# A change to a kernel

A Trainium2 kernel in Tile. Each change is traced through the code before it is run; then its result is given, and at the end why.

## The inputs

From the reference program:

~~~python
D_MODEL = 2048
BATCH = 1
SEQ = 256
DEPTH = 2
N_MIXERS = 2
EXPAND = 2
BRANCH = EXPAND * D_MODEL
HEAD = 64
R_HEADS = BRANCH // HEAD
LORA_DECAY = 96
LORA_ICLR = 96
SHIFT_COLS = 3 * BRANCH + 2 * LORA_DECAY + 2 * LORA_ICLR
R_IN_COLS = SHIFT_COLS + BRANCH
CHUNK = 128
G_GROUPS = 16
G_GROUP_W = BRANCH // G_GROUPS
N_RWKV = (DEPTH + 1) // 2
N_GMLP = DEPTH // 2
RMS_EPS = 1e-5
LN_EPS = 1e-5
GN_EPS = 64e-5
kernel_name = "bidir_rwkv7_sgu_interleaved"
_first_inputs = setup_inputs
_narrow_inputs = setup_inputs
~~~

The reference program's inputs, by name, type and shape:

~~~text
x: float32 [1, 256, 2048]
norm_g: float32 [2, 2048]
final_norm_g: float32 [2048]
rwkv_w_in: float32 [1, 2048, 16768]
rwkv_mu_prev: float32 [1, 12672]
rwkv_mu_next: float32 [1, 12672]
rwkv_w0: float32 [1, 2, 4096]
rwkv_w_up: float32 [1, 2, 96, 4096]
rwkv_a0: float32 [1, 2, 4096]
rwkv_a_up: float32 [1, 2, 96, 4096]
rwkv_k_k: float32 [1, 4096]
rwkv_k_a: float32 [1, 4096]
rwkv_r_k: float32 [1, 64, 64]
rwkv_ln_w: float32 [1, 4096]
rwkv_ln_b: float32 [1, 4096]
rwkv_w_out: float32 [1, 4096, 2048]
gmlp_w_in: float32 [1, 2048, 12288]
gmlp_ln_g: float32 [1, 4096]
gmlp_ln_b: float32 [1, 4096]
gmlp_w_s: float32 [1, 16, 128, 128]
gmlp_b_s: float32 [1, 16, 128]
gmlp_w_out: float32 [1, 4096, 2048]
~~~

## The kernel

This version passes the check below.

~~~python
import math
from collections import deque
from contextlib import ExitStack
from functools import partial
import concourse.bass as bass
import concourse.tile as tile
from concourse import mybir
from concourse.masks import make_identity
F32 = mybir.dt.float32
F32R = mybir.dt.float32r
AF = mybir.ActivationFunctionType
ALU = mybir.AluOpType
PSUM = bass.MemoryType.PSUM
DRAM = bass.MemoryType.DRAM
RMS_EPS = 1e-5
LN_EPS = 1e-5
GN_EPS = 64e-5
def trunk(tc, x, norm_g, final_norm_g, w_in, mu_prev, mu_next, w0, w_up, a0, a_up, k_k, k_a, r_k,
          ln_w, ln_b, w_out, g_w_in, g_ln_g, g_ln_b, g_w_s, g_b_s, g_w_out, out):
    nc = tc.nc
    V, S, G, PE = nc.vector, nc.scalar, nc.gpsimd, nc.tensor
    P = 128
    T = x.shape[1]
    D = x.shape[2]
    KT = D // P
    E = w_out.shape[1]
    NCT = E // P
    NB = NCT // 2
    LR = w_up.shape[2]
    SHIFT = mu_prev.shape[1]
    C = 64
    NC = T // C
    TT = T // P
    assert T == 256
    x2 = x[0]
    w_in, w_out, g_w_in, g_w_out = w_in[0], w_out[0], g_w_in[0], g_w_out[0]
    cE = -0.5 * math.exp(-0.5)
    top = ExitStack()
    cp = top.enter_context(tc.tile_pool(name="cp", bufs=1))
    zp = top.enter_context(tc.tile_pool(name="zp", bufs=1))
    dp = top.enter_context(tc.tile_pool(name="dp", bufs=1, space=DRAM))
    wp = top.enter_context(tc.tile_pool(name="wp", bufs=3))
    raw_pools = [wp]
    RAW = 1024
    PERIOD, CT, TSUB, TBT, TEO = 76.0, 11.0, 50.0, 36.0, 1.2
    TUP = 43.0
    psm = top.enter_context(tc.tile_pool(name="psm", bufs=1, space=PSUM))
    def sm(name, tag="pg", bufs=2):
        return psm.tile([P, 512], F32, tag=tag, name=name, bufs=bufs)
    n0 = ExitStack()
    n0p = n0.enter_context(tc.tile_pool(name="n0", bufs=1))
    xv = x2.rearrange("(t p) d -> p t d", p=P)
    xt = [n0p.tile([P, D], F32, name=f"xt{tt}") for tt in range(TT)]
    for d0 in range(0, D, D // 2):
        for tt in range(TT):
            nc.sync.dma_start(xt[tt][:, d0:d0 + D // 2], xv[:, tt, d0:d0 + D // 2])
    ident = cp.tile([P, P], F32, name="ident")
    make_identity(nc, ident)
    halfpow = cp.tile([P, 8], F32, name="halfpow")
    G.memset(halfpow, -0.5)
    bones = cp.tile([P, 2], F32, name="bones")
    G.memset(bones, 0.0)
    G.memset(bones[0:64, 0:1], 1.0)
    G.memset(bones[64:128, 1:2], 1.0)
    ones2 = cp.tile([P, 2, 64], F32, name="ones2")
    G.memset(ones2, 0.0)
    G.memset(ones2[0:64, 0], 1.0)
    G.memset(ones2[64:128, 1], 1.0)
    def rms(ssq, name, pool, eng):
        n = ssq.shape[1]
        rstd = pool.tile([P, n], F32, name=name)
        eng.tensor_scalar(ssq, ssq, 1.0 / D, RMS_EPS, ALU.mult, ALU.add)
        G.tensor_tensor(rstd, ssq, halfpow[:, :n], ALU.pow)
        return rstd
    def square_sums(src, d0, part, pool, name):
        for tt in range(TT):
            junk = pool.tile([P, 512], F32, tag="junk", name=f"junk_{name}{d0}_{tt}", bufs=1)
            S.activation(junk, src[tt], AF.Square, accum_out=part[:, tt, d0 // 512:d0 // 512 + 1])
    def total(part, name, pool):
        ssq = pool.tile([P, part.shape[1]], F32, name=name)
        V.tensor_reduce(ssq, part, mybir.AxisListType.X, ALU.add)
        return ssq
    part0 = n0p.tile([P, TT, 2], F32, name="part0")
    for i in range(2):
        for tt in range(TT):
            junk = n0p.tile([P, D // 2], F32, tag="junk", name=f"junk_n0{i}_{tt}")
            S.activation(junk, xt[tt][:, i * (D // 2):(i + 1) * (D // 2)], AF.Square, accum_out=part0[:, tt, i:i + 1])
    ssq0 = n0p.tile([P, TT], F32, name="ssq0")
    G.tensor_tensor(ssq0, part0[:, :, 0], part0[:, :, 1], ALU.add)
    rstd0 = rms(ssq0, "rstd0", n0p, G)
    def rows(ap):
        return ap.rearrange("(r p) -> r p", p=P)
    n3 = 3 * NCT
    plist = [("ng", rows(norm_g.rearrange("i d -> (i d)"))),
             ("mp", rows(mu_prev[0, 0:n3 * P])), ("mn", rows(mu_next[0, 0:n3 * P])),
             ("w0", rows(w0[0].rearrange("d e -> (d e)"))), ("a0", rows(a0[0].rearrange("d e -> (d e)"))),
             ("kk", rows(k_k[0])), ("ka", rows(k_a[0])), ("rk", rows(r_k[0].rearrange("h n -> (h n)"))),
             ("lnw", rows(ln_w[0])), ("lnb", rows(ln_b[0]))]
    ncols = sum(a.shape[0] for _, a in plist)
    pc = cp.tile([P, ncols], F32, name="pc")
    col = {}
    o = 0
    with tc.tile_pool(name="pr", bufs=6) as pr:
        groups, cur, n = [], [], 0
        for name, a in plist:
            if n + a.shape[0] > P:
                groups.append(cur)
                cur, n = [], 0
            cur.append((name, a))
            n += a.shape[0]
        groups.append(cur)
        for gi, grp in enumerate(groups):
            n = sum(a.shape[0] for _, a in grp)
            st = pr.tile([P, P], F32, tag="st", name=f"st{gi}")
            r0 = 0
            for name, a in grp:
                nc.sync.dma_start(st[r0:r0 + a.shape[0], :], a)
                col[name] = pc[:, o + r0:o + r0 + a.shape[0]]
                r0 += a.shape[0]
            pt = sm(f"pt{gi}")
            PE.transpose(pt[:, :n], st[:n, :], ident[:n, :n])
            V.tensor_copy(pc[:, o:o + n], pt[:, :n])
            o += n
        lst = pr.tile([8, LR], F32, name="lst")
        nc.sync.dma_start(lst[0:4, :], mu_prev[0, n3 * P:SHIFT].rearrange("(r p) -> r p", p=LR))
        nc.sync.dma_start(lst[4:8, :], mu_next[0, n3 * P:SHIFT].rearrange("(r p) -> r p", p=LR))
        pt = sm("ptl")
        PE.transpose(pt[:LR, :8], lst, ident[:8, :8])
        lmu = cp.tile([LR, 8], F32, name="lmu")
        V.tensor_copy(lmu, pt[:LR, :8])
    def times(name, m):
        V.tensor_scalar(col[name], col[name], m, None, ALU.mult)
        return col[name]
    def one_minus(name, a, b, p):
        t = cp.tile([p, a.shape[1]], F32, name=name)
        V.tensor_tensor(t, a, b, ALU.add)
        V.tensor_scalar(t, t, -1.0, 1.0, ALU.mult, ALU.add)
        return t
    c0 = one_minus("c0", col["mp"], col["mn"], P)
    lc0 = one_minus("lc0", lmu[:, 0:4], lmu[:, 4:8], LR)
    hw0, ha0 = [[t[:, d * NCT:(d + 1) * NCT] for d in range(2)] for t in (times("w0", 0.5), times("a0", 0.5))]
    nkkc = times("kk", -1.0)
    kah = times("ka", 0.5)
    kab = cp.tile([P, NCT], F32, name="kab")
    V.tensor_scalar(kab, kah, -1.0, 1.0, ALU.mult, ALU.add)
    oT0 = dp.tile([E, T], F32, name="oT0")
    queue, ready = deque(), deque()
    def raw_tile(name):
        raw_pools.append(raw_pools.pop(0))
        return raw_pools[0].tile([P, RAW], F32, tag="raw", name=f"raw_{name}", bufs=2)
    def want(src, a, b, name):
        queue.append((src, a, b, name))
    def convert(src, a, b, name):
        rows_ = src[0].shape[0] if isinstance(src, list) else P
        def three(t):
            return t[:rows_, :a * b].rearrange("p (a b) -> p a b", b=b)
        raw = three(raw_tile(name))
        if isinstance(src, list):
            n = a // len(src)
            for i, s in enumerate(src):
                nc.sync.dma_start(raw[:, i * n:(i + 1) * n], s)
        else:
            nc.sync.dma_start(raw, src)
        hi = three(wp.tile([P, RAW], F32R, tag="whi", name=f"whi_{name}"))
        lo = three(wp.tile([P, RAW], F32R, tag="wlo", name=f"wlo_{name}"))
        S.copy(hi, raw)
        V.tensor_tensor(lo, raw, hi.bitcast(F32), ALU.subtract)
        return a, hi, lo
    def fetch():
        while queue and len(ready) < 3:
            ready.append(convert(*queue.popleft()))
        return ready.popleft()
    def mm3(acc, a, b, first, last):
        PE.matmul(acc, a[0], b[0], start=first, stop=False, skip_group_check=True)
        PE.matmul(acc, a[0], b[1], start=False, stop=False, skip_group_check=True)
        PE.matmul(acc, a[1], b[0], start=False, stop=last, skip_group_check=True)
    def run(steps):
        for _ in steps:
            pass
    def want_cols(w, c_off, b, name):
        a = min(KT, 1 << int(math.log2(RAW // b)))
        wv = w.rearrange("(k p) c -> p k c", p=P)
        for k0 in range(0, KT, a):
            want(wv[:, k0:k0 + a, c_off:c_off + b], a, b, f"{name}{k0}")
    def project(width, accs, zT):
        m = width // len(accs)
        k = 0
        while k < KT:
            n, hi, lo = fetch()
            for j in range(n):
                for i, acc in enumerate(accs):
                    cs = slice(i * m, (i + 1) * m)
                    mm3(acc, (hi[:, j, cs], lo[:, j, cs]), (zT[0][:, k], zT[1][:, k]),
                        k == 0 and i % 2 == 0, k == KT - 1)
                k += 1
                yield
    def acc_pair(name):
        return sm(name, "acc").rearrange("p (i t) -> p i t", i=2)
    zT = (zp.tile([P, KT, T], F32R, tag="zh", name="zh"), zp.tile([P, KT, T], F32R, tag="zl", name="zl"))
    def split_tile(z, k, ps, gcol):
        S.activation(z[0][:, k], ps, AF.Identity, scale=gcol[:, k:k + 1])
        V.scalar_tensor_tensor(z[1][:, k], ps, gcol[:, k:k + 1], z[0][:, k].bitcast(F32), ALU.mult, ALU.subtract)
    for k in range(KT):
        if k % 4 == 0:
            cs = slice(k * P, (k + 4) * P)
            V.tensor_scalar(xt[0][:, cs], xt[0][:, cs], rstd0[:, 0:1], None, ALU.mult)
            S.mul(xt[1][:, cs], xt[1][:, cs], rstd0[:, 1:2])
        pt = sm(f"pt_n0{k}", ("pg", "acc")[k % 2])[:, :T]
        for tt in range(TT):
            PE.transpose(pt[:, tt * P:(tt + 1) * P], xt[tt][:, k * P:(k + 1) * P], ident)
        split_tile(zT, k, pt, col["ng"][:, 0:KT])
    n0.close()
    ph = ExitStack()
    c2 = ph.enter_context(tc.tile_pool(name="c2", bufs=1, reuse_waits="tile"))
    fr = ph.enter_context(tc.tile_pool(name="fr", bufs=1, reuse_waits="tile"))
    se = ph.enter_context(tc.tile_pool(name="se", bufs=1, reuse_waits="tile"))
    sc = ph.enter_context(tc.tile_pool(name="sc", bufs=1, reuse_waits="tile"))
    H = [slice(0, 64), slice(64, 128)]
    smask = c2.tile([P, T + 1], F32, name="smask")
    G.memset(smask, 1.0)
    G.memset(smask[:, 0:T + 1:C], 0.0)
    gmask = c2.tile([P, 2, 2, C], F32, name="gmask")
    brow = c2.tile([P, 1], F32, name="brow")
    for rows_, key in ((H[0], False), (H[1], True)):
        G.memset(brow[rows_], 1.0 if key else -0.5)
        G.memset(gmask[rows_], 1.0 if key else -0.5)
        for d in range(2):
            for q in range(2):
                base, chan, step = -1 + q, -1, 1
                if d == 1 and q == 1:
                    base, chan, step = (0, 1, -1) if key else (C - 1, -1, -1)
                elif d == 1 and key:
                    base, chan, step = -C, 1, 1
                gm = gmask[rows_, d, q]
                G.affine_select(out=gm, in_=gm, pattern=[[step, C]], base=base, channel_multiplier=chan,
                                compare_op=ALU.is_ge, fill=0.0)
    TTs = c2.tile([P, 16, C], F32, name="TTs")
    G.memset(TTs, 0.0)
    LT = [c2.tile([LR, 4, T], F32R, name=f"LT{t}") for t in "hl"]
    NL = 4 * LR // P
    lpair = [sm(f"lacc{i}", ("pf", "pq")[i], 1).rearrange("p (i t) -> p i t", i=2) for i in range(2)]
    laccs = [lpair[i // 2][:, i % 2] for i in range(NL)]
    want_cols(w_in, n3 * P, 4 * LR, "lora")
    segment = dict(r=0, k=E, v=2 * E, g=SHIFT)
    plan = []
    for p in range(NB + 1):
        plan.append([(s, b) for s, b in (("k", p), ("r", p), ("u", p), ("g", p - 2), ("v", p - 1)) if 0 <= b < NB])
    plan[NB].append(("g", NB - 1))
    for todo in plan:
        for s, b in todo:
            if s == "u":
                want([w_[0, :, :, b * 2 * P:(b + 1) * 2 * P].rearrange("d k c -> k d c") for w_ in (w_up, a_up)],
                     4, 2 * P, f"wu{b}")
            else:
                want_cols(w_in, segment[s] + b * 2 * P, 2 * P, f"w{s}{b}_")
    run(project(NL * P, laccs, zT))
    def low_rank():
        la = [fr.tile([P, 2, T], F32, tag="TA", name=f"la{i}", bufs=2) for i in range(2)]
        lr = [fr.tile([P, 2, T], F32, tag="TH", name=f"lr{i}", bufs=2) for i in range(2)]
        yield 1
        c = 0
        while c < 4 * LR:
            i, r, s = c // LR, c % LR, c % P
            n = min(LR - r, P - s)
            if r != s:
                n = 64 if r % 64 == 0 and s % 64 == 0 and n >= 64 else 32
            S.copy(la[i // 2][r:r + n, i % 2], laccs[c // P][s:s + n])
            c += n
            yield 1 + c / LR
        for i in range(4):
            a, t = la[i // 2][:LR, i % 2], lr[i // 2][:LR, i % 2]
            yield 5 + 3 * i
            S.activation(t, a, AF.Identity, scale=lc0[:, i:i + 1])
            V.scalar_tensor_tensor(t[:, 1:], a[:, :T - 1], lmu[:, i:i + 1], t[:, 1:], ALU.mult, ALU.add)
            V.scalar_tensor_tensor(t[:, :T - 1], a[:, 1:], lmu[:, 4 + i:5 + i], t[:, :T - 1], ALU.mult, ALU.add)
            if i < 2:
                S.activation(t, t, AF.Tanh)
            S.copy(LT[0][:, i], t)
            V.tensor_tensor(LT[1][:, i], t, LT[0][:, i].bitcast(F32), ALU.subtract)
    def shifted(acc, dst, b, m):
        for cl in range(2):
            a = acc[:, cl]
            j = m * NCT + 2 * b + cl
            S.activation(dst[:, cl], a, AF.Identity, scale=c0[:, j:j + 1])
            V.scalar_tensor_tensor(dst[:, cl, 1:], a[:, :T - 1], col["mp"][:, j:j + 1], dst[:, cl, 1:],
                                   ALU.mult, ALU.add)
            V.scalar_tensor_tensor(dst[:, cl, :T - 1], a[:, 1:], col["mn"][:, j:j + 1], dst[:, cl, :T - 1],
                                   ALU.mult, ALU.add)
    def head_sums(src, name):
        ps = sm(name, "pf", 1)[:, :TT * 4].rearrange("p (t h) -> p t h", h=4)
        for cl in range(2):
            for tt in range(TT):
                PE.matmul(ps[:, tt, 2 * cl:2 * cl + 2], src[:, cl, tt * P:(tt + 1) * P], bones, start=True, stop=True)
        return ps
    def head_bcast(src, name, tag, bufs, ex):
        S.copy(ex.rearrange("p t h n -> p (t h) n"),
               src.rearrange("p t h -> p (t h)").unsqueeze(2).to_broadcast([P, TT * 4, 64]))
        ps = sm(name, tag, bufs).rearrange("p (c t) -> p c t", c=2)
        for cl in range(2):
            for tt in range(TT):
                PE.transpose(ps[:, cl, tt * P:(tt + 1) * P],
                             ex[:, tt, 2 * cl:2 * cl + 2].rearrange("p h n -> p (h n)"), ident)
        return ps
    def scan_order(v, d, natural=False):
        if d == 0:
            return v
        return v[:, ::-1] if natural else v[:, ::-1, ::-1]
    def tok(t):
        return t.rearrange("p l (c t) -> p (l c) t", t=C)
    MT = PERIOD / 16
    dt = 4 * MT / KT
    def mains(todo, st):
        slot = dict(k=0, r=4, g=8, v=12) if "k" in dict(todo) else dict(g=0, v=4)
        last = -4
        for s, b in todo:
            if s == "u":
                st[b]["wu"] = fetch()
                continue
            last = max(last + 4, slot[s])
            yield last * MT
            acc = acc_pair(f"acc{s}{b}")
            for i, _ in enumerate(project(2 * P, [acc[:, 0], acc[:, 1]], zT)):
                yield last * MT + i * dt
            if s == "g":
                SG = fr.tile([P, 2, T], F32, tag="SG", name=f"SG{b}")
                S.activation(SG, acc, AF.Tanh, scale=0.5)
                V.scalar_tensor_tensor(SG, SG, 1.0, acc, ALU.add, ALU.mult)
                st[b]["SG"] = SG
            elif s == "v":
                Vt = fr.tile([P, 2, T], F32, tag="Vt", name=f"Vt{b}", bufs=2)
                shifted(acc, Vt, b, 2)
                st[b]["Vt"] = Vt
            else:
                t = fr.tile([P, 2, T], F32, tag=f"{s}t", name=f"{s}t{b}")
                shifted(acc, t, b, dict(r=0, k=1)[s])
                st[b][dict(r="Rt", k="Kt")[s]] = t
        if todo[-1] == ("g", NB - 1):
            for i, _ in enumerate(early_first()):
                yield last * MT + 4 * MT + i
    def factors(b, f):
        cts = (2 * b, 2 * b + 1)
        t0 = 4 * MT + 1
        yield t0
        Kt = f["Kt"]
        SQ = fr.tile([P, 2, T], F32, tag="SS", name=f"SQ{b}")
        for cl in range(2):
            S.activation(SQ[:, cl], Kt[:, cl], AF.Square, scale=nkkc[:, cts[cl]:cts[cl] + 1])
        yield t0 + 2
        n2 = fr.tile([P, TT, 4], F32, tag="n2", name=f"n2_{b}")
        V.tensor_scalar(n2, head_sums(SQ, f"hs_k{b}"), 1e-24, None, ALU.max)
        rn = fr.tile([P, TT, 4], F32, tag="rn", name=f"rn{b}")
        G.tensor_tensor(rn.rearrange("p a b -> p (a b)"), n2.rearrange("p a b -> p (a b)"), halfpow, ALU.pow)
        yield t0 + 8
        rnb = head_bcast(rn, f"hb_k{b}", "pf", 1, fr.tile([P, TT, 4, 64], F32, tag="SS", name=f"exk{b}"))
        yield t0 + 12
        NK = fr.tile([P, 2, T], F32, tag="NK", name=f"NK{b}")
        for cl in range(2):
            V.scalar_tensor_tensor(NK[:, cl], Kt[:, cl], nkkc[:, cts[cl]:cts[cl] + 1], rnb[:, cl], ALU.mult, ALU.mult)
        PA = sc.tile([P, NC, 2, 2], F32, tag="PA", name=f"PA{b}", bufs=3)
        AR = sc.tile([P, 2, 2, NC, 2, C], F32, tag="AR", name=f"AR{b}", bufs=2)
        yield TUP
        _, wh, wl = f["wu"]
        ups = []
        for d in range(2):
            th = fr.tile([P, 2, T], F32, tag="TH", name=f"TH{b}_{d}", bufs=2)
            ta = fr.tile([P, 2, T], F32, tag="TA", name=f"TA{b}_{d}", bufs=2)
            for wi, (dst, hb) in enumerate(((th, hw0), (ta, ha0))):
                up = sm(f"up{b}_{d}_{wi}", "pf", 1).rearrange("p (c t) -> p c t", c=2)
                i = 2 * wi + d
                for cl in range(2):
                    cs = slice(cl * P, (cl + 1) * P)
                    mm3(up[:, cl], (wh[:, i, cs], wl[:, i, cs]), (LT[0][:, i], LT[1][:, i]), cl == 0, True)
                for cl in range(2):
                    S.activation(dst[:, cl], up[:, cl], AF.Tanh, scale=0.5, bias=hb[d][:, cts[cl]:cts[cl] + 1])
                yield TUP + 2 * (2 * d + wi + 1)
            ups.append((th, ta))
        KD = []
        for d in range(2):
            t = (TUP + 4, PERIOD * 0.7)[d]
            yield t
            th, ta = ups[d]
            S.activation(th, th, AF.Identity, bias=1.0)
            yield t + 1
            ss = fr.tile([P, 2 * T], F32, tag="SS", name=f"SS{b}_{d}")
            for cl in range(2):
                i0, i1, i2 = ss[:, cl * T:(cl + 1) * T], smask[:, d:d + T], th[:, cl]
                if d == 1:
                    i0, i1, i2 = i0[:, ::-1], i1[:, ::-1], i2[:, ::-1]
                V.tensor_tensor_scan(i0, i1, i2, 0.0, ALU.mult, ALU.add)
            yield t + 2
            et = fr.tile([P, 2, NC, C + 1], F32, tag="Et", name=f"Et{b}_{d}")
            ef = et.rearrange("p l c t -> p (l c) t")
            sv = ss.rearrange("p (c t) -> p c t", t=C)
            if d == 0:
                G.memset(ef[:, :, 0:1], 1.0)
                e_in, e_ex = ef[:, :, 1:C + 1], ef[:, :, 0:C]
            else:
                G.memset(ef[:, :, C:C + 1], 1.0)
                e_in, e_ex = ef[:, :, 0:C], ef[:, :, 1:C + 1]
            S.activation(e_in, sv, AF.Exp, scale=cE)
            S.activation(ss, ss, AF.Exp, scale=-cE)
            pe = et[:, :, :, C] if d == 0 else et[:, ::-1, ::-1, 0]
            G.tensor_copy(PA[:, :, d, :], pe.rearrange("p l c -> p c l"))
            yield t + 4
            for cl in range(2):
                j = cts[cl]
                S.activation(th[:, cl], ta[:, cl], AF.Identity, scale=kah[:, j:j + 1], bias=kab[:, j:j + 1])
            G.tensor_tensor(th, th, Kt, ALU.mult)
            yield t + 6
            V.scalar_tensor_tensor(ta, ta, 1.0, NK, ALU.add, ALU.mult)
            if d == 0:
                yield PERIOD * 0.6
                BK = se.tile([P, 2, 2, NC, 2, C], F32, tag="BK", name=f"BK{b}")
            def slot(q, natural):
                return scan_order(BK[:, d].rearrange("p l c q t -> p (l c) q t")[:, :, q], d, natural)
            V.tensor_tensor(slot(0, False), tok(ta), sv, ALU.mult)
            G.tensor_tensor(slot(1, True), tok(th), sv, ALU.mult)
            V.tensor_tensor(scan_order(AR[:, d, :, :, 0].rearrange("p l c t -> p (l c) t"), d), tok(NK), e_ex, ALU.mult)
            yield PERIOD * (0.63, 0.9)[d]
            V.tensor_tensor(scan_order(AR[:, d, :, :, 1].rearrange("p l c t -> p (l c) t"), d, True), tok(f["Rt"]), e_in,
                            ALU.mult)
            KD.append(th)
        G.tensor_tensor(KD[0], KD[0], KD[1], ALU.add)
        yield PERIOD * 0.94
        BQ = fr.tile([P, 2, T], F32, tag="BQ", name=f"BQ{b}", bufs=2)
        for cl in range(2):
            V.scalar_tensor_tensor(BQ[:, cl], f["Rt"][:, cl], col["rk"][:, cts[cl]:cts[cl] + 1], KD[0][:, cl],
                                   ALU.mult, ALU.mult)
        f.update(PA=PA, AR=AR, BK=BK, BQ=BQ)
    def grams(b, f):
        AR, BK = f["AR"], f["BK"]
        Gs = sc.tile([P, 2, 16, 2 * C], F32, tag="Gs", name=f"Gs{b}", bufs=2)
        for h in range(2):
            for d in range(2):
                for cl in range(2):
                    gp = sm(f"gp{b}_{h}{d}{cl}").rearrange("p (c q t) -> p c q t", c=NC, q=2)
                    for c in range(NC):
                        bk = BK[H[h], d, cl, c].rearrange("p q t -> p (q t)")
                        PE.matmul(gp[:, c].rearrange("p q t -> p (q t)"), bk,
                                  AR[H[h], d, cl, c].rearrange("p q t -> p (q t)"), start=True, stop=True)
                        yield 2 * (h * 4 + d * 2 + cl + (c + 1) / NC)
                    u0 = (d * 2 + cl) * NC
                    V.tensor_tensor(Gs[:, h, u0:u0 + NC], gp.rearrange("p c q t -> p c (q t)"),
                                    gmask[:, d].rearrange("p q t -> p (q t)").unsqueeze(1).to_broadcast([P, NC, 2 * C]),
                                    ALU.mult)
        f["Gs"] = Gs
    def transposed_factors(b, f):
        yield TBT
        BK = f["BK"]
        BT = sc.tile([P, 2, 16, C], F32, tag="BT", name=f"BT{b}")
        for h in range(2):
            for d in range(2):
                bp = sm(f"bp{b}_{h}{d}").rearrange("p (u k) -> p u k", k=C)
                for cl in range(2):
                    for c in range(NC):
                        bk = BK[H[h], d, cl, c].rearrange("p q t -> p (q t)")
                        PE.transpose(bp[:, cl * NC + c], bk, ident[H[h], H[h]])
                S.mul(BT[:, h, d * 8:(d + 1) * 8], bp, brow)
                yield TBT + 2 + h * 2 + d
        f["BT"] = BT
    def inverses(b, f):
        Gs, AR = f["Gs"], f["AR"]
        def lane(name):
            return se.tile([P, 32, 32], F32, tag="ln", name=f"{name}{b}", bufs=3)
        Dt = lane("Dt")
        NQ = sc.tile([P, 16, 32], F32, tag="vy", name=f"NQ{b}", bufs=2)
        G.memset(Dt[:, :, 16:32], 0.0)
        for h in range(2):
            for q in range(2):
                r0 = h * 64 + q * 32
                S.copy(Dt[r0:r0 + 32, :, 0:16].rearrange("p t u -> p u t"), Gs[q * 32:q * 32 + 32, h, :, q * 32:q * 32 + 32])
            S.copy(NQ[h * 64:h * 64 + 32], Gs[0:32, h, :, 32:64])
        yield 18
        La, Lt = lane("La"), lane("Lt")
        V.transpose(La.rearrange("p a b -> p (a b)"), Dt.rearrange("p a b -> p (a b)"))
        G.tensor_scalar(Lt, La, 1.0, 0.0, ALU.mult, ALU.add)
        G.memset(Lt.rearrange("p a b -> p (a b)")[:, 0:1024:33], 1.0)
        for h in range(2):
            S.copy(Gs[H[0], h, :, 0:C], AR[H[h], :, :, :, 0].rearrange("p d l c t -> p (d l c) t"))
        TD = lane("TD")
        for j in range(1, 31):
            yield 21 + (TSUB - 21) * j / 31
            n = 31 - j
            tv = TD.rearrange("p a b -> p (a b)")[:, :n * j].rearrange("p (i s) -> p i s", s=j)
            V.tensor_tensor(tv, La[:, j + 1:, j:j + 1].to_broadcast([P, n, j]),
                            Lt[:, j:j + 1, 0:j].to_broadcast([P, n, j]), ALU.mult)
            V.tensor_tensor(Lt[:, j + 1:, 0:j], Lt[:, j + 1:, 0:j], tv, ALU.add)
        yield TSUB
        Tn = lane("Tn")
        V.transpose(TD.rearrange("p u t -> p t u"), Lt)
        V.transpose(Tn.rearrange("p u s -> p s u"), Lt.rearrange("p t s -> p s t"))
        qp = sm(f"qp{b}", "pq", 1).rearrange("p (u t) -> p u t", t=32)
        R0 = [slice(h * 64, h * 64 + 32) for h in range(2)]
        R1 = [slice(h * 64 + 32, h * 64 + 64) for h in range(2)]
        yield TSUB + 3
        for u in range(16):
            for h in range(2):
                PE.matmul(qp[R1[h], u], NQ[R0[h], u], Tn[R0[h], u], start=True, stop=True)
        for h in range(2):
            S.copy(NQ[R1[h]], qp[R1[h]])
        yield TSUB + 5
        for u in range(16):
            for h in range(2):
                PE.matmul(qp[R0[h], u], NQ[R1[h], u], TD[R1[h], u], start=True, stop=True)
        yield TSUB + 7
        for h in range(2):
            S.copy(TTs[R0[h], :, 32:64], qp[R0[h]])
            S.copy(TTs[R0[h], :, 0:32], TD[R0[h], 0:16])
            S.copy(TTs[R1[h], :, 32:64], TD[R1[h], 0:16])
    def values(b, f):
        Vt = f["Vt"]
        SUV = sc.tile([P, 2, 2, 2, NC, C], F32, tag="SUV", name=f"SUV{b}")
        for cl in range(2):
            vp = sm(f"vp{b}_{cl}", "pq", 1).rearrange("p (c n) -> p c n", c=NC)
            yield 2 * (cl + 1)
            for c in range(NC):
                PE.matmul(vp[H[1], c], Vt[:, cl, c * C:(c + 1) * C], ident, start=True, stop=True)
            v = vp[H[1]].rearrange("p c (h n) -> p h c n", h=2)
            S.copy(SUV[H[1], :, 0, cl], v)
            S.copy(SUV[H[1], :, 1, 1 - cl, ::-1], v)
        RC = sc.tile([P, 2, 2, NC, C], F32, tag="RC", name=f"RC{b}")
        S.copy(RC.rearrange("p d l c t -> p (d l c) t"),
               f["AR"][:, :, :, :, 1].rearrange("p d l c t -> p (d l c) t"))
        f.update(SUV=SUV, RC=RC)
    def chain(b, f):
        Gs, BT, SUV, RC, PA = f["Gs"], f["BT"], f["SUV"], f["RC"], f["PA"]
        yp = psm.tile([P, 2, NC, C], F32, tag="yp", name=f"yp{b}")
        V.memset(yp, 0.0)
        DL = [(d, l) for d in range(2) for l in range(2)]
        def part(name, i):
            return sm(f"{name}{b}_{i}", "pc", 1)[:, :256].rearrange("p (n v) -> p n v", v=C)
        SJ = None
        for i in range(NC):
            t = 9 + CT * i
            yield t
            xp = part("xp", i)
            for d, l in DL:
                for h in range(2):
                    rs = H[1] if i == 0 else slice(0, 128)
                    PE.matmul(xp[H[h], d * 2 + l], Gs[rs, h, (d * 2 + l) * NC + i, 0:C], SUV[rs, h, d, l, i],
                              start=True, stop=True)
            Xs = sc.tile([P, 4, C], F32, tag="Xs", name=f"Xs{b}_{i}")
            S.copy(Xs, xp)
            yield t + CT * 0.27
            up = part("uu", i)
            for d, l in DL:
                for h in range(2):
                    PE.matmul(up[H[h], d * 2 + l], TTs[H[h], (d * 2 + l) * NC + i], Xs[H[h], d * 2 + l],
                              start=True, stop=True)
            for h in range(2):
                S.copy(SUV[H[0], h, :, :, i].rearrange("p d l v -> p (d l) v"), up[H[h]])
            yield t + CT * 0.54
            if i < NC - 1:
                sp = part("sp", i)
                for d, l in DL:
                    for h in range(2):
                        PE.matmul(sp[H[h], d * 2 + l], BT[:, h, (d * 2 + l) * NC + i], SUV[:, h, d, l, i],
                                  start=True, stop=True)
                Sn = sc.tile([P, 4, C], F32, tag="SJ", name=f"SJ{b}_{i}", bufs=2)
                pb = PA[:, i].rearrange("p d l -> p (d l)").unsqueeze(2).to_broadcast([P, 4, C])
                if i == 0:
                    V.tensor_tensor(Sn, sp, pb, ALU.mult)
                else:
                    V.tensor_tensor(Sn, sp, SJ, ALU.add)
                    V.tensor_tensor(Sn, Sn, pb, ALU.mult)
                for h in range(2):
                    S.copy(SUV[H[0], h, :, :, i + 1].rearrange("p d l v -> p (d l) v"), Sn[H[h]])
            yield t + CT * 0.8
            for d, l in DL:
                yc = yp[:, l if d == 0 else 1 - l, i if d == 0 else NC - 1 - i]
                for h in range(2):
                    if i > 0:
                        PE.matmul(yc[H[h]], RC[H[h], d, l, i], SJ[H[h], d * 2 + l],
                                  start=False, stop=False, skip_group_check=True)
                    PE.matmul(yc[H[h]], Gs[:, h, (d * 2 + l) * NC + i, C:2 * C], SUV[:, h, d, l, i],
                              start=False, stop=False, skip_group_check=True)
            if i < NC - 1:
                SJ = Sn
        f["yp"] = yp
    def finish(b, f):
        tf = 9 + CT * 3.9
        yield tf
        yp, Vt = f["yp"], f["Vt"]
        st6 = sc.tile([P, 8, 6], F32, tag="st6", name=f"st6_{b}")
        mv = sc.tile([P, 8, 2], F32, tag="mv", name=f"mv{b}")
        ypf = yp.rearrange("p l c v -> p (l c) v")
        for n in range(8):
            V.bn_stats(st6[:, n], ypf[:, n])
            V.bn_aggr(mv[:, n], st6[:, n])
        rs = sc.tile([P, 8], F32, tag="rs", name=f"rs{b}")
        nm = sc.tile([P, 8], F32, tag="nm", name=f"nm{b}")
        G.tensor_scalar(rs, mv[:, :, 1], GN_EPS, 0.0, ALU.add, ALU.add)
        G.tensor_tensor(rs, rs, halfpow, ALU.pow)
        V.scalar_tensor_tensor(nm, mv[:, :, 0], -1.0, rs, ALU.mult, ALU.mult)
        yield tf + 4
        yn = sc.tile([P, 16, 32], F32, tag="vy", name=f"yn{b}", bufs=2)
        YT = yn.rearrange("p a b -> p (a b)").rearrange("p (l t) -> p l t", l=2)
        yn = yn.rearrange("p a b -> p (a b)").rearrange("p (n v) -> p n v", v=C)
        for n in range(8):
            S.activation(yn[:, n], ypf[:, n], AF.Identity, scale=rs[:, n:n + 1], bias=nm[:, n:n + 1])
        bb = sm(f"bb{b}", "pc", 1).rearrange("p (c t) -> p c t", c=2)
        PE.matmul(bb, ones2.rearrange("p h n -> p (h n)"), f["BQ"], start=True, stop=True)
        OT = sc.tile([P, 2, T], F32, tag="vy", name=f"OT{b}", bufs=2)
        V.tensor_tensor(OT, bb, Vt, ALU.mult)
        yield tf + 8
        yt = sm(f"yt{b}", "pc", 1).rearrange("p (l t) -> p l t", l=2)
        for cl in range(2):
            for c in range(NC):
                for h in range(2):
                    PE.matmul(yt[H[h], cl, c * C:(c + 1) * C], yn[H[h], cl * NC + c], ident[H[h], H[h]],
                              start=True, stop=True)
        SG = f["SG"]
        for cl in range(2):
            j = 2 * b + cl
            S.activation(YT[:, cl], yt[:, cl], AF.Identity, scale=col["lnw"][:, j:j + 1], bias=col["lnb"][:, j:j + 1])
        V.tensor_tensor(OT, OT, YT, ALU.add)
        V.tensor_tensor(OT, OT, SG, ALU.mult)
        f["OT"] = OT
        nc.scalar.dma_start(oT0[b * 2 * P:(b + 1) * 2 * P].rearrange("(l p) t -> p l t", p=P), OT)
    def before(b, f):
        yield from grams(b, f)
        yield from inverses(b, f)
    def after(b, f):
        yield from values(b, f)
        yield from chain(b, f)
        yield from finish(b, f)
    NM = D // 512
    HE = NCT // 2
    def out_weights(w, m, e0, e1, name):
        wv = w.rearrange("(e p) m -> p e m", p=P)
        for e in range(e0, e1, 2):
            want(wv[:, e:e + 2, m * 512:(m + 1) * 512], 2, 512, f"{name}{m}_{e}")
    def out_part(accs, o, e0, e1):
        e = e0
        while e < e1:
            n, hi, lo = fetch()
            for j in range(n):
                oh, ol = o(e)
                for tt in range(TT):
                    ts_ = slice(tt * P, (tt + 1) * P)
                    mm3(accs[tt], (oh[:, ts_], ol[:, ts_]), (hi[:, j], lo[:, j]), e == 0, e == NCT - 1)
                e += 1
                yield
    banks = [0]
    def bank(name):
        banks[0] += 1
        return sm(name, ("acc", "pg")[(banks[0] - 1) // 2 % 2])
    def out_banks(m, name):
        return [bank(f"{name}{m}_{tt}") for tt in range(TT)]
    def halve(o, e0, n, src):
        S.mul(o[0][:, e0:e0 + n], src, 0.5)
        V.scalar_tensor_tensor(o[1][:, e0:e0 + n], src, 0.5, o[0][:, e0:e0 + n].bitcast(F32), ALU.mult, ALU.subtract)
    def load_out(o, e0, e1, stage, step):
        for e in range(e0, e1, step):
            n = min(step, e1 - e)
            raw = stage(f"o{e1}_{e}")[:, :n * T].rearrange("p (e t) -> p e t", t=T)
            nc.scalar.dma_start(raw, oT0[e * P:(e + n) * P].rearrange("(e p) t -> p e t", p=P))
            halve(o(e, n), 0, n, raw)
    early, most = min(2, NM), min(3, NM)
    for e in range(0, NCT, 4):
        for m in range(early):
            out_weights(w_out, m, e, min(e + 4, NCT - 2), "o")
    for m in range(early, most):
        out_weights(w_out, m, 0, NCT - 2, "o")
    for m in range(most):
        out_weights(w_out, m, NCT - 2, NCT, "o")
    oaccs = {}
    def one(o):
        return lambda e: [t[:, 0] for t in o(e, 1)]
    def early_first():
        pair = [[fr.tile([P, 2, T], F32R, tag=t, name=f"{t}_o{i}", bufs=n) for i, (t, n) in enumerate(tags)]
                for tags in ((("kt", 1), ("rt", 1)), (("TA", 2), ("TA", 2)))]
        def o(e, n):
            return [t[:, e % 2:e % 2 + n] for t in pair[e // 2]]
        load_out(o, 0, 4, stage, 2)
        oaccs[0] = [sm(f"oacc0_0_{tt}") for tt in range(TT)]
        yield from out_part(oaccs[0], one(o), 0, 4)
        oaccs["first"] = o
    def stage(name):
        t = fr.tile([P, 2, T], F32, tag="TH", name=name, bufs=2)
        return t.rearrange("p a b -> p (a b)")
    def early_out():
        yield 4
        oA = [zp.tile([P, HE, T], F32R, tag=t, name=f"{t}_o0") for t in ("zh", "zl")]
        oC = sc.tile([P, 2, 16, 2 * C], F32R, tag="Gs", name="oCh", bufs=2)
        oC = oC.rearrange("p h u n -> p (h u n)").rearrange("p (e t) -> p e t", t=T)
        oD = [sc.tile([P, 2, 2, NC, 2, C], F32R, tag="AR", name=f"oCl{i}", bufs=2)
              .rearrange("p d l c q t -> p (d l c q t)").rearrange("p (e t) -> p e t", t=T) for i in range(2)]
        def o(e, n):
            if e < HE:
                return [t[:, e:e + n] for t in oA]
            e -= HE
            return [oC[:, e:e + n], oD[e // 8][:, e % 8:e % 8 + n]]
        for m in range(1, early):
            oaccs[m] = out_banks(m, "oacc0_")
        t = 5
        for e in range(0, NCT, 4):
            load_out(o, e + 4, min(e + 8, NCT - 2), stage, 2)
            for m in range(early):
                if e > 0 or m > 0:
                    for _ in out_part(oaccs[m], one(o if e > 0 else oaccs["first"]), e, min(e + 4, NCT - 2)):
                        yield t
                        t += TEO
        load_out(o, 0, 4, stage, 2)
        for m in range(early, most):
            oaccs[m] = [sm(f"oacc0_{m}_{tt}", ("pf", "pq")[tt], 1) for tt in range(TT)]
            for _ in out_part(oaccs[m], one(o), 0, NCT - 2):
                yield t
                t += TEO
        yield 1000
        oL = sc.tile([P, 2, 16, 2 * C], F32R, tag="Gs", name="oL", bufs=2)
        oL = oL.rearrange("p h u n -> p (h u n)").rearrange("p (e t) -> p e t", t=T)
        halve((oL, oL[:, 2:4]), 0, 2, st[NB - 1]["OT"])
        for m in range(most):
            run(out_part(oaccs[m], lambda e: [oL[:, e - NCT + 2 + i] for i in (0, 2)], NCT - 2, NCT))
        oaccs["A"] = oA
    st = [{} for _ in range(NB)]
    for p in range(NB + 2):
        act = [mains(plan[p], st) if p <= NB else early_out()]
        if p == 0:
            act.append(low_rank())
        if p < NB:
            act.append(factors(p, st[p]))
        if 0 < p <= NB:
            act += [before(p - 1, st[p - 1]), transposed_factors(p - 1, st[p - 1])]
        if p > 1:
            act.append(after(p - 2, st[p - 2]))
        act = [[0.0, i, g] for i, g in enumerate(act)]
        while act:
            cur = min(act, key=lambda a: a[:2])
            try:
                cur[0] = max(cur[0], next(cur[2]))
            except StopIteration:
                act.remove(cur)
    ph.close()
    raw_pools.append(top.enter_context(tc.tile_pool(name="wp2", bufs=2, reuse_waits="tile")))
    op = top.enter_context(tc.tile_pool(name="op", bufs=1, reuse_waits="tile"))
    hp = top.enter_context(tc.tile_pool(name="hp", bufs=1, reuse_waits="tile"))
    gt = top.enter_context(tc.tile_pool(name="gt", bufs=2, reuse_waits="tile"))
    for m in range(most, NM):
        out_weights(w_out, m, 0, NCT, "o")
    nst = E // 512
    gwv = g_w_in.rearrange("(k p) c -> p k c", p=P)
    for n in range(nst):
        for k0 in range(0, KT, 2):
            want(gwv[:, k0:k0 + 2, E + n * 512:E + (n + 1) * 512], 2, 512, f"v{n}_{k0}")
    NG = E // 256
    for g in range(NG):
        want_cols(g_w_in, g * 256, 256, f"u{g}_")
        want_cols(g_w_in, 2 * E + g * 256, 256, f"g{g}_")
    for m in range(NM):
        out_weights(g_w_out, m, 0, NCT, "p")
    h1 = [hp.tile([P, TT, 512], F32, name=f"h1_{m}") for m in range(NM)]
    for m in range(NM):
        nc.scalar.dma_start(h1[m], xv[:, :, m * 512:(m + 1) * 512])
    oA = oaccs["A"]
    oB = [op.tile([P, HE, T], F32R, tag=t, name=f"{t}_o0") for t in ("bh", "bl")]
    def o0(e, n):
        o = oA if e < HE else oB
        return [t[:, e % HE:e % HE + n] for t in o]
    z1 = [hp.tile([P, KT, T], F32R, name=f"z1{t}") for t in "hl"]
    part1 = hp.tile([P, TT, NM], F32, name="part1")
    for m in range(NM):
        if m >= most:
            oaccs[m] = [sm(f"oacc0_{m}_{tt}", ("pc", "yp")[tt], 1) for tt in range(TT)]
            run(out_part(oaccs[m], one(o0), 0, HE))
            load_out(o0, HE, NCT, lambda name: gt.tile([P, 2, T], F32, tag="U", name=name)
                     .rearrange("p a b -> p (a b)"), 2)
            run(out_part(oaccs[m], one(o0), HE, NCT))
        for tt in range(TT):
            V.tensor_tensor(h1[m][:, tt], oaccs[m][tt], h1[m][:, tt], ALU.add)
        square_sums([h1[m][:, tt] for tt in range(TT)], m * 512, part1, gt, "n1")
        for j in range(4):
            k = 4 * m + j
            pt = sm(f"pt_n1{k}", "pg")[:, :T]
            for tt in range(TT):
                PE.transpose(pt[:, tt * P:(tt + 1) * P], h1[m][:, tt, j * P:(j + 1) * P], ident)
            split_tile(z1, k, pt, col["ng"][:, KT:2 * KT])
    rstd1 = rms(total(part1, "ssq1", hp), "rstd1", hp, V)
    rx = gt.tile([P, TT, P], F32, tag="U", name="rx")
    S.copy(rx, rstd1.unsqueeze(2).to_broadcast([P, TT, P]))
    pt = sm("pt_rb", "pf", 1)[:, :T]
    for tt in range(TT):
        PE.transpose(pt[:, tt * P:(tt + 1) * P], rx[:, tt], ident)
    rb = hp.tile([P, T], F32, name="rb")
    S.copy(rb, pt)
    rb2 = rb.unsqueeze(1).to_broadcast([P, 2, T])
    wsT = hp.tile([P, NG, P], F32, name="wsT")
    for g0 in range(0, NG, 4):
        ws = gt.tile([P, 4, P], F32, tag="gb", name=f"ws{g0}")
        nc.scalar.dma_start(ws, g_w_s[0, g0:g0 + 4].rearrange("g i j -> i g j"))
        pt = sm(f"wst{g0}", "pq", 1)
        for g in range(4):
            PE.transpose(pt[:, g * P:(g + 1) * P], ws[:, g], ident)
        S.copy(wsT[:, g0:g0 + 4], pt.rearrange("p (g i) -> p g i", i=P))
    bsb = hp.tile([P, NG, P], F32, name="bsb")
    nc.scalar.dma_start(bsb, g_b_s[0].partition_broadcast(P))
    vn = [op.tile([P, TT, E // 2], F32, tag=t, name=f"vn_{t}") for t in ("bh", "bl")]
    def vcols(tt, c, n):
        return vn[c // (E // 2)][:, tt, c % (E // 2):c % (E // 2) + n]
    vst = hp.tile([P, TT, nst, 6], F32, name="vst")
    for n in range(nst):
        accs = out_banks(n, "vacc")
        k = 0
        while k < KT:
            m, hi, lo = fetch()
            for j in range(m):
                for tt in range(TT):
                    ts_ = slice(tt * P, (tt + 1) * P)
                    mm3(accs[tt], (z1[0][:, k, ts_], z1[1][:, k, ts_]), (hi[:, j], lo[:, j]), k == 0, k == KT - 1)
                k += 1
        for tt in range(TT):
            vs = vcols(tt, n * 512, 512)
            S.activation(vs, accs[tt], AF.Gelu_apprx_tanh, scale=rstd1[:, tt:tt + 1])
            V.bn_stats(vst[:, tt, n], vs)
    vmv = hp.tile([P, TT, 2], F32, name="vmv")
    for tt in range(TT):
        V.bn_aggr(vmv[:, tt], vst[:, tt].rearrange("p n s -> p (n s)"))
    vrs = hp.tile([P, TT], F32, name="vrs")
    V.tensor_scalar(vrs, vmv[:, :, 1], LN_EPS, None, ALU.add)
    G.tensor_tensor(vrs, vrs, halfpow[:, :TT], ALU.pow)
    pA = [zp.tile([P, HE, T], F32R, tag=t, name=f"{t}_o1") for t in ("zh", "zl")]
    pB = None
    for g in range(NG):
        if g == NG // 2:
            pB = [op.tile([P, HE, T], F32R, tag="bh", name="bh_o1"), hp.tile([P, HE, T], F32R, name="bl_o1")]
        U = gt.tile([P, 2, T], F32, tag="U", name=f"U{g}")
        Ga = gt.tile([P, 2, T], F32, tag="Ga", bufs=1, name=f"Ga{g}")
        Gt = gt.tile([P, 2, T], F32, tag="Gt", bufs=1, name=f"Gt{g}")
        ua = bank(f"uacc{g}").rearrange("p (i t) -> p i t", i=2)
        run(project(256, [ua[:, 0], ua[:, 1]], z1))
        V.tensor_tensor(U, ua, rb2, ALU.mult)
        S.activation(U, U, AF.Gelu_apprx_tanh)
        ga = bank(f"gacc{g}").rearrange("p (i t) -> p i t", i=2)
        run(project(256, [ga[:, 0], ga[:, 1]], z1))
        V.tensor_tensor(Ga, ga, rb2, ALU.mult)
        S.activation(Gt, Ga, AF.Tanh, scale=0.5)
        V.scalar_tensor_tensor(Gt, Gt, 1.0, Ga, ALU.add, ALU.mult)
        G.tensor_tensor(U, U, Gt, ALU.mult)
        gb = gt.tile([P, 2, 256], F32, tag="gb", name=f"gb{g}")
        nc.scalar.dma_start(gb[:, 0], g_ln_g[0, g * 256:(g + 1) * 256].partition_broadcast(P))
        nc.scalar.dma_start(gb[:, 1], g_ln_b[0, g * 256:(g + 1) * 256].partition_broadcast(P))
        for tt in range(TT):
            vs = vcols(tt, g * 256, 256)
            V.tensor_scalar(vs, vs, vmv[:, tt, 0:1], vrs[:, tt:tt + 1], ALU.subtract, ALU.mult)
            V.tensor_tensor(vs, vs, gb[:, 0], ALU.mult)
            V.tensor_tensor(vs, vs, gb[:, 1], ALU.add)
        sp = sm(f"sgu{g}", ("pf", "pq")[g % 2], 1).rearrange("p (n i) -> p n i", i=P)
        for cl in range(2):
            for tt in range(TT):
                PE.matmul(sp[:, cl * TT + tt], vcols(tt, g * 256 + cl * P, P), wsT[:, g], start=True, stop=True)
        s1 = gt.tile([P, 4, P], F32, tag="s1", bufs=1, name=f"s1_{g}")
        V.tensor_tensor(s1, sp, bsb[:, g:g + 1].to_broadcast([P, 4, P]), ALU.add)
        V.tensor_tensor(s1, s1, U.rearrange("p l (t i) -> p (l t) i", i=P), ALU.mult)
        halve(pA if g < NG // 2 else pB, 2 * g % HE, 2, s1.rearrange("p (l t) i -> p l (t i)", l=2))
    part2 = hp.tile([P, TT, NM], F32, name="part2")
    ov = out[0].rearrange("(t p) d -> p t d", p=P)
    for m in range(NM):
        accs = out_banks(m, "oacc1_")
        def o1(e):
            return [t[:, e % HE] for t in (pA if e < HE else pB)]
        e1 = NCT if m < NM - 1 else NCT - 6
        run(out_part(accs, o1, 0, e1))
        rest = [fetch() for _ in range(e1, NCT, 2)]
        fg = gt.tile([P, 512], F32, tag="gb", name=f"fg{m}")
        nc.scalar.dma_start(fg, final_norm_g[m * 512:(m + 1) * 512].partition_broadcast(P))
        for tt in range(TT):
            ts_ = slice(tt * P, (tt + 1) * P)
            for e in range(e1, NCT):
                oh, ol = o1(e)
                _, hi, lo = rest[(e - e1) // 2]
                mm3(accs[tt], (oh[:, ts_], ol[:, ts_]), (hi[:, e % 2], lo[:, e % 2]), e == 0, e == NCT - 1)
        for tt in range(TT):
            V.tensor_tensor(h1[m][:, tt], accs[tt], h1[m][:, tt], ALU.add)
            junk = gt.tile([P, 512], F32, tag="junk", name=f"junk_n2{m}_{tt}", bufs=1)
            S.activation(junk, h1[m][:, tt], AF.Square, accum_out=part2[:, tt, m:m + 1])
            V.tensor_tensor(h1[m][:, tt], h1[m][:, tt], fg, ALU.mult)
    for tt in range(TT):
        rstd2 = rms(total(part2[:, tt:tt + 1], f"ssq2_{tt}", hp), f"rstd2_{tt}", hp, V)
        for m in range(NM):
            if m % 2 == 0:
                V.tensor_scalar(h1[m][:, tt], h1[m][:, tt], rstd2, None, ALU.mult)
                nc.sync.dma_start(ov[:, tt, m * 512:(m + 1) * 512], h1[m][:, tt])
            else:
                S.mul(h1[m][:, tt], h1[m][:, tt], rstd2)
                nc.scalar.dma_start(ov[:, tt, m * 512:(m + 1) * 512], h1[m][:, tt])
    top.close()
_INS = ['x', 'norm_g', 'final_norm_g', 'rwkv_w_in', 'rwkv_mu_prev', 'rwkv_mu_next', 'rwkv_w0', 'rwkv_w_up',
        'rwkv_a0', 'rwkv_a_up', 'rwkv_k_k', 'rwkv_k_a', 'rwkv_r_k', 'rwkv_ln_w', 'rwkv_ln_b', 'rwkv_w_out',
        'gmlp_w_in', 'gmlp_ln_g', 'gmlp_ln_b', 'gmlp_w_s', 'gmlp_b_s', 'gmlp_w_out']
_OUTS = [((1, 256, 2048), 'float32')]
def kernel(**inputs):
    import numpy as _np
    import concourse.bacc as _bacc
    import concourse.tile as _tile
    from concourse import mybir as _mybir
    from concourse.bass_utils import run_bass_kernel_spmd as _run
    nc = _bacc.Bacc("TRN2", target_bir_lowering=False, num_devices=1)
    arrays, args = {}, []
    for name in _INS:
        a = _np.ascontiguousarray(inputs[name])
        arrays[f"in_{name}_dram"] = a
        args.append(nc.dram_tensor(f"in_{name}_dram", a.shape, _mybir.dt.from_np(a.dtype), kind="ExternalInput").ap())
    for i, (shape, dtype) in enumerate(_OUTS):
        dt = _mybir.dt.from_np(_np.dtype(dtype))
        args.append(nc.dram_tensor(f"out_{i}_dram", shape, dt, kind="ExternalOutput").ap())
    with _tile.TileContext(nc, schedule_with_timeline_sim=True) as tc:
        trunk(tc, *args)
    r = _run(nc, [arrays], core_ids=[0])
    got = tuple(r.results[0][f"out_{i}_dram"] for i in range(len(_OUTS)))
    return got[0]
~~~

## The check

Each version is built for the chip and then run in the instruction-level simulator with its race detector on. The run must end, and the outputs must be finite and agree with the reference within bounds. A version can fail by a data race, a semaphore race, a deadlock, NaN or inf, wrong values, a read of memory that it has not written, or a refusal by the build. The simulator fills memory that was never written with NaN and refuses most reads of bytes that still belong to an earlier tile. Tile gives a tile its slot at its first write; tiles of one tag take their slots in the order in which the code first writes them, while other ready work may be reordered; a deadlock over slots is found when the kernel is built. The race detector takes semaphore waits and drains, with what follows from them, as order. Queue order serves between TensorE's matmuls and transposes, except in the row-tile case below; on another engine it does not order a compute instruction's write after an earlier compute instruction's read, whatever the distance. It also counts as data races, when nothing orders them, two engines on one PSUM bank and 32-partition quadrant, reads included; two matmuls from different row tiles of one tiling mode into one bank and quadrant; and two Pool instructions in which different Q7 cores both read or both write the same 16 partitions, the cores being counted from each operand's start partition. A wait on an engine's compute instruction covers its earlier compute instructions. Most reads of SBUF or PSUM bytes last written under another tensor's name are refused, padding included.

## Change 1, to the kernel above

~~~diff
--- before.py
+++ after.py
@@ -242,10 +242,12 @@
     laccs = [lpair[i // 2][:, i % 2] for i in range(NL)]
     want_cols(w_in, n3 * P, 4 * LR, "lora")
     segment = dict(r=0, k=E, v=2 * E, g=SHIFT)
+    GL, SGB = 1, 2
     plan = []
     for p in range(NB + 1):
-        plan.append([(s, b) for s, b in (("k", p), ("r", p), ("u", p), ("g", p - 2), ("v", p - 1)) if 0 <= b < NB])
-    plan[NB].append(("g", NB - 1))
+        plan.append([(s, b) for s, b in (("k", p), ("r", p), ("u", p), ("v", p - 1), ("g", p - GL)) if 0 <= b < NB])
+    if GL == 2:
+        plan[NB].append(("g", NB - 1))
     for todo in plan:
         for s, b in todo:
             if s == "u":
@@ -310,7 +312,7 @@
     MT = PERIOD / 16
     dt = 4 * MT / KT
     def mains(todo, st):
-        slot = dict(k=0, r=4, g=8, v=12) if "k" in dict(todo) else dict(g=0, v=4)
+        slot = dict(k=0, r=4, g=12, v=8) if "k" in dict(todo) else dict(v=0, g=4)
         last = -4
         for s, b in todo:
             if s == "u":
@@ -322,7 +324,7 @@
             for i, _ in enumerate(project(2 * P, [acc[:, 0], acc[:, 1]], zT)):
                 yield last * MT + i * dt
             if s == "g":
-                SG = fr.tile([P, 2, T], F32, tag="SG", name=f"SG{b}")
+                SG = fr.tile([P, 2, T], F32, tag="SG", name=f"SG{b}", bufs=SGB)
                 S.activation(SG, acc, AF.Tanh, scale=0.5)
                 V.scalar_tensor_tensor(SG, SG, 1.0, acc, ALU.add, ALU.mult)
                 st[b]["SG"] = SG
@@ -334,9 +336,9 @@
                 t = fr.tile([P, 2, T], F32, tag=f"{s}t", name=f"{s}t{b}")
                 shifted(acc, t, b, dict(r=0, k=1)[s])
                 st[b][dict(r="Rt", k="Kt")[s]] = t
-        if todo[-1] == ("g", NB - 1):
+        if ("g", NB - 1) in todo:
             for i, _ in enumerate(early_first()):
-                yield last * MT + 4 * MT + i
+                yield 12 * MT + i
     def factors(b, f):
         cts = (2 * b, 2 * b + 1)
         t0 = 4 * MT + 1
~~~

### Trace

1. Hunks, in order.
 - Plan: adds `GL, SGB = 1, 2`. The per-period list becomes k, r, u, v(p-1), g(p-1), and the appended `("g", NB - 1)` is skipped. This touches the order of `queue`.
 - Slots in `mains`: v and g swap places. This touches the `acc` PSUM tag and the emission times.
 - `SG` gets `bufs=SGB`, so tag `SG` in pool `fr` has two slots instead of one.
 - End of `mains`: the test becomes membership, and the yield becomes `12 * MT + i`. This touches `early_first` and its tags kt, rt, TA, TH and PSUM tag `pg`.

2. Plan by hand. BRANCH = 4096, so NCT = 32 and NB = 16.
 - p=0: k0, r0, u0. p=1: k1, r1, u1, v0, g0.
 - p=8: k8, r8, u8, v7, g7. p=15: k15, r15, u15, v14, g14. p=16: v15, g15.
 - Every block 0..15 of v and g appears exactly once. The `want_cols` loop walks the same lists as `mains`, so each `fetch()` pops the chunk its consumer expects.
 - Only `mains` fetches during these periods; `factors` uses `f["wu"]`. Weight order closes.

3. Are the slot times consistent?
 - With k present, `last` goes 0, 4, then 8 for v and 12 for g. The u branch leaves `last` alone.
 - At p=16, `dict(v=0, g=4)` gives 0 and 4. Keys cover all segments met; no KeyError.

4. Does `("g", NB - 1) in todo` fire once? g15 occurs only in plan[16], so `early_first` runs once.
 - Before, `last` ended at 8 there, giving 8·MT + 4·MT. Now it is 12·MT = 57, the same.
 - `cur[0] = max(...)` accepts the jump from about 8·MT.
 - `early_first` takes two `pg` banks and holds them. `grams` ends its `pg` use near time 16, and `transposed_factors` runs from 36 to about 42. Both precede 57 in emission, so no later `pg` request waits on the held banks. `qp` is on tag `pq`. Closed.

5. Is `SG` defined before `finish` reads it?
 - `SG{b}` is written in period b+1 by `st[b]["SG"] = SG`. `after(b)` runs in period b+2, and `SG = f["SG"]` is met there.
 - b=0: written p=1, read p=2. b=7: p=8, p=9. b=15: p=16, p=17. Closed.

6. Could a slot wait on `SG` close a cycle, or overwrite a value still needed?
 - In period p with k present, `SG{p-1}` is emitted around time 76, and `finish(p-2)` reads `SG{p-2}` near 60. Both can be live in the two slots.
 - `SG{p-1}` reuses the slot of `SG{p-3}`, whose last read, `V.tensor_tensor(OT, OT, SG, ALU.mult)`, was emitted in period p-1.
 - At p=3, SG2 takes SG0's slot, read in p=2. At p=16, SG15 takes SG13's slot, read in p=15. Release always precedes the new first write in code, so `bufs=SGB` closes it.

7. `Vt` is now written earlier in its period. Does it collide?
 - `Vt{p-1}` reuses the slot of `Vt{p-3}`, read by `values` and `finish` in period p-1.
 - At p=16, v15 starts at time 0 while `values(14)` reads Vt14, which is in the other slot. Vt13 was last read in p=15. Closed by `bufs=2`.

8. Does the changed consumer after u upset the weight slots?
 - `fetch` for u leaves wu popped and two chunks ready. The next `fetch` converts a third chunk, which needs a slot in `whi` (three slots, one held by wu), while wu's readers are emitted from TUP = 43.
 - That fetch comes at 8·MT = 38 for v. In the old order it came at 38 for g, with the same four-k chunks: 256 columns, a = 1024/256 = 4.
 - Do wu's readers depend on v? The `up` matmuls need `LT`, a `pf` bank, and evacuation into TH/TA. None reads `Vt`, `SG` or `acc`.
 - The v accumulation can start on its two ready chunks and then wait; the `up` work is independent and may be placed before it. No cycle.
 - At p=1, v0 now sits at 38 rather than 57. `LT` was emitted in p=0 by `low_rank`, so the argument holds there too.

9. PSUM `acc`. `acc_pair` rotates two banks; the v bank is released by `shifted`, the g bank by the two `SG` instructions.
 - Neither evacuation waits on anything later in code (steps 6 and 7). ScalarE and VectorE readers of one bank are separate instructions on one tile, which Tile serializes by bank.
 - `early_out` takes `acc` banks for m=1 after both p=16 accumulations. Closed.

10. Does the extra `SG` buffer fit? It adds 2·256·4 = 2048 bytes per partition. Live bytes while `ph` is open, padded to 32:
 - cp: 512+32+32+512+2048+32+384+32+128 = 3712.
 - zp: 2·16384 = 32768. wp: 8192+12288+12288 = 32768.
 - c2: 1056+1024+32+4096+8192 = 14400.
 - fr, new: TA 4096, TH 4096, SG 4096, Vt 4096, kt 2048, rt 2048, SS 2048, n2 32, rn 32, NK 2048, Et 2080, BQ 4096 = 30816.
 - se: 8192+12288 = 20480.
 - sc: PA 192, AR 16384, Gs 32768, BT 8192, vy 4096, SUV 8192, RC 4096, Xs 1024, SJ 2048, st6 192, mv 64, rs 32, nm 32 = 77312.
 - Sum: 212256. The Trainium skill's SBUF page gives 224 KiB less 16 KiB of descriptor scratch, about 208 KiB, or about 212800. Left over: about 550 bytes.
 - It fits, narrowly. Padding to 64 would add some 350 bytes and still fit. `n0` and `pr` are closed before these pools open. Small builder constants, if any, are not printed.

11. Tail of the trunk. `early_out` reuses zh and zl after g15's last matmul on `zT`, emitted in p=16, so the slots release beforehand.
 - `early_first` reuses kt, rt, TA, TH after `factors(15)`, emitted in p=15. Its `oT0` blocks 0 and 1 were stored in p=2 and p=3.
 - `load_out` in p=17 reads up to row tile 29, stored by `finish(14)` in p=16. The last pair comes from `st[NB - 1]["OT"]`.
 - Arithmetic of v and g is unchanged, so values hold.

12. Weighing. Order, slots and liveness close. The riskiest new access is the `SG{p-1}` write while `SG{p-2}` is still unread, closed by `bufs=SGB` with value 2. The remaining risk is the space margin of about 550 bytes, which the sum places inside the limit. The forecast is a pass.

Verdict before the run: it passes the check (chance of passing: 88 in 100).

### Result

The version deadlocked.

~~~text
DeadlockException: Deadlock detected!
Tile bp15_01_18017 (needed by I-18018, InstMatmult from kernel.py::459) is waiting for a slot of tag 'pg' of pool 'psm' (bufs=2); all of that tag's slots are held by oacc0_0_0_17985, oacc0_0_1_17986.
Tile raw_o3_10_19608 (needed by I-19609, InstDMACopy from kernel.py::163) is waiting for a slot of tag 'raw' of pool 'wp' (bufs=2); all of that tag's slots are held by raw_o3_2_19548, raw_o3_6_19572.
If the tiles on a line above must be live at the same time, raise bufs= for their tag or give some of them another tag.
  line 909, in kernel: with _tile.TileContext(nc, schedule_with_timeline_sim=True) as tc:
~~~

## Trying a fix

The first line says that `bp15_01` finds both `pg` slots held by `oacc0_0_0` and `oacc0_0_1`. The second, `raw_o3_10` behind `raw_o3_2` and `raw_o3_6`, is likely the later weight stream stalled behind it. Step 4 takes 57 as the time `early_first` starts, but a generator runs to its first yield before `yield 12 * MT + i` gives a time. With `dict(v=0, g=4)` the last projection yield of g15 is 19 + 15 * 1.1875 = 36.8. The banks are taken there, after `bp15_00` at 36 and before `bp15_01` at 38. They stay open until the last pair, which needs block 15. Formerly g15 ended at 55.8, past 42. The cure can be to hold back the call itself, keeping the new slots; no other printed start needs this.

~~~diff
--- before.py
+++ after.py
@@ -338,4 +338,5 @@
                 st[b][dict(r="Rt", k="Kt")[s]] = t
         if ("g", NB - 1) in todo:
+            yield 12 * MT
             for i, _ in enumerate(early_first()):
                 yield 12 * MT + i
~~~

The added yield comes after the `SG15` evacuation and before `early_first` is entered, so its two banks are requested at 57, while the last `bp15` tile is requested by 41. `inverses`, `chain` and `finish` use `pq`, `pc` and `yp`, so no later `pg` request in that period remains. No tile or byte is added. Remaining risks are the narrow margin of about 550 bytes and a fault behind the deadlock, in the shifted pool layout or the tail; neither looks likely. Chance of passing: 88 in 100.

The patched version passed the check.

The run confirms that entering `early_first` at 57 removes the deadlock, and that nothing behind it fails the check; it was not run on a chip. The patch cures the fault and keeps the plan, the slots and `bufs=SGB`. It gives up only the emission of the early output work straight after g15. It does not show that 57 is the earliest safe time.

## Why change 1 failed

The rule, stated with the check, is that tiles of one tag are first written in code order. Here that order is the one in which the generators are resumed, and the work that frees the early output banks, down to `st[NB - 1]["OT"]`, lies behind the tile that waits for them. Before the change, g15 at 8·MT = 38 kept the entry late enough.

On a chip. The build stops while the instructions are being ordered, so no program exists and nothing reaches a chip.

The trace in hindsight. Step 4 went wrong. It named the right tag and both parties, then closed on "Now it is 12·MT = 57, the same" and "Both precede 57 in emission". It took the first yielded time as the time at which the body starts.

Step 3 had already set g to slot 4 in period 16, and step 4 itself quoted 36 to about 42 for `transposed_factors`. Setting the end of g15 against those numbers would have shown the overlap. The jump "from about 8·MT" was noted there and passed over.

Step 11 looked at `early_first` again, but checked its SBUF tags and its `oT0` reads and not its PSUM banks. Step 12 carried the error of step 4 into "Order, slots and liveness close" and named the space margin as the remaining risk. The byte sum in step 10 recounts to 212256, and the patched version, which keeps the second `SG` buffer, passed.

To carry over. When a change moves work among generators interleaved by yielded times, take a block's start as the largest time its generator has yielded before it, and check which tiles of a shared tag it first writes before its own first yield, especially if they are held until work still to be emitted has finished.
